# A change to a kernel

A Trainium2 kernel in Tile. Each change is traced through the code before it is run; then its result is given, and at the end why.

## The reference

~~~python
import math
import jax, jax.numpy as jnp
from jax import lax
import numpy as np
D_MODEL = 2048
BATCH = 1
SEQ = 512
DEPTH = 1
CHUNK = 64
GDN_HEAD_DIM = 128
GDN_WIDTH = D_MODEL // 2
GDN_HEADS = GDN_WIDTH // GDN_HEAD_DIM
SC_WIDTH = D_MODEL - GDN_WIDTH
GDN_CONV = 4
SC_CONV = 3
FFN_CONV = 3
N_MEM = 256
XATTN_HEADS = 4
XATTN_HEAD_DIM = D_MODEL // XATTN_HEADS
D_FF = ((8 * D_MODEL // 3 + 255) // 256) * 256
N_MIX_IN = 4 * GDN_WIDTH + 2 * GDN_HEADS + 3 * SC_WIDTH
EPS = 1e-6
kernel_name = 'hybrid_gdn_shortconv_memxattn_convffn'
def rmsnorm(x, w):
    xf = x.astype(jnp.float32)
    y = xf * lax.rsqrt(jnp.mean(xf * xf, axis=-1, keepdims=True) + EPS)
    return (y * w.astype(jnp.float32)).astype(x.dtype)
def l2norm(x):
    return x * lax.rsqrt(jnp.sum(x * x, axis=-1, keepdims=True) + EPS)
def causal_dwconv(x, w):
    K = w.shape[0]
    S = x.shape[1]
    w = w.astype(x.dtype)
    xp = jnp.pad(x, ((0, 0), (K - 1, 0), (0, 0)))
    y = xp[:, 0:S] * w[0]
    for j in range(1, K):
        y = y + xp[:, j:j + S] * w[j]
    return y
def gated_delta_rule(q, k, v, g, beta):
    Bsz, S, H, DK = q.shape
    DV = v.shape[-1]
    N = S // CHUNK
    def to_chunks(t):
        t = t.reshape((Bsz, N, CHUNK, H) + t.shape[3:])
        return jnp.moveaxis(t, 3, 1)
    q, k, v, g, beta = (to_chunks(t) for t in (q, k, v, g, beta))
    q = q * (DK ** -0.5)
    g = jnp.cumsum(g, axis=-1)
    causal = jnp.tril(jnp.ones((CHUNK, CHUNK), dtype=bool))
    strict = jnp.tril(jnp.ones((CHUNK, CHUNK), dtype=bool), k=-1)
    decay = jnp.exp(jnp.where(causal, g[..., :, None] - g[..., None, :], -jnp.inf))
    k_beta = k * beta[..., None]
    a_strict = jnp.where(strict, jnp.einsum('bhncd,bhnmd->bhncm', k_beta, k) * decay, 0.0)
    eye = jnp.eye(CHUNK, dtype=jnp.float32)
    rhs = jnp.concatenate([v * beta[..., None], k_beta * jnp.exp(g)[..., None]], axis=-1)
    sol = lax.linalg.triangular_solve(eye + a_strict, rhs, left_side=True, lower=True,
                                      unit_diagonal=True)
    u, w = sol[..., :DV], sol[..., DV:]
    attn = jnp.einsum('bhncd,bhnmd->bhncm', q, k) * decay
    q_dec = q * jnp.exp(g)[..., None]
    g_last = g[..., -1]
    k_dec = k * jnp.exp(g_last[..., None] - g)[..., None]
    def step(state, xs):
        q_i, k_i, u_i, w_i, attn_i, gl_i = xs
        v_new = u_i - jnp.einsum('bhcd,bhde->bhce', w_i, state)
        o_i = (jnp.einsum('bhcd,bhde->bhce', q_i, state)
               + jnp.einsum('bhcm,bhme->bhce', attn_i, v_new))
        state = (state * jnp.exp(gl_i)[..., None, None]
                 + jnp.einsum('bhcd,bhce->bhde', k_i, v_new))
        return state, o_i
    xs = tuple(jnp.moveaxis(t, 2, 0) for t in (q_dec, k_dec, u, w, attn, g_last))
    state0 = jnp.zeros((Bsz, H, DK, DV), jnp.float32)
    _, o = lax.scan(step, state0, xs)
    return jnp.transpose(o, (1, 0, 3, 2, 4)).reshape(Bsz, S, H, DV)
def gdn_group(proj, conv_w, a_log, dt_bias, out_gain):
    Bsz, S, _ = proj.shape
    W, H, Dh = GDN_WIDTH, GDN_HEADS, GDN_HEAD_DIM
    qkv = jax.nn.silu(causal_dwconv(proj[..., :3 * W], conv_w)).astype(jnp.float32)
    q = l2norm(qkv[..., :W].reshape(Bsz, S, H, Dh))
    k = l2norm(qkv[..., W:2 * W].reshape(Bsz, S, H, Dh))
    v = qkv[..., 2 * W:].reshape(Bsz, S, H, Dh)
    z = proj[..., 3 * W:4 * W].reshape(Bsz, S, H, Dh)
    b_raw = proj[..., 4 * W:4 * W + H].astype(jnp.float32)
    a_raw = proj[..., 4 * W + H:4 * W + 2 * H].astype(jnp.float32)
    beta = jax.nn.sigmoid(b_raw)
    g = -jnp.exp(a_log.astype(jnp.float32)) * jax.nn.softplus(a_raw + dt_bias.astype(jnp.float32))
    o = gated_delta_rule(q, k, v, g, beta)
    o = rmsnorm(o, out_gain).astype(proj.dtype) * jax.nn.silu(z)
    return o.reshape(Bsz, S, W)
def shortconv_group(proj, conv_w):
    off = 4 * GDN_WIDTH + 2 * GDN_HEADS
    b_gate = proj[..., off:off + SC_WIDTH]
    c_gate = proj[..., off + SC_WIDTH:off + 2 * SC_WIDTH]
    h = proj[..., off + 2 * SC_WIDTH:off + 3 * SC_WIDTH]
    return b_gate * causal_dwconv(c_gate * h, conv_w)
def memory_xattn(h, mem_n, w_q, w_k, w_v, w_o):
    Bsz, S, _ = h.shape
    q = (h @ w_q).reshape(Bsz, S, XATTN_HEADS, XATTN_HEAD_DIM)
    k = (mem_n @ w_k).reshape(Bsz, N_MEM, XATTN_HEADS, XATTN_HEAD_DIM)
    v = (mem_n @ w_v).reshape(Bsz, N_MEM, XATTN_HEADS, XATTN_HEAD_DIM)
    s = jnp.einsum('bshd,bmhd->bhsm', q, k).astype(jnp.float32) * (XATTN_HEAD_DIM ** -0.5)
    p = jax.nn.softmax(s, axis=-1).astype(v.dtype)
    o = jnp.einsum('bhsm,bmhd->bshd', p, v).reshape(Bsz, S, D_MODEL)
    return o @ w_o
def conv_ffn(h, w_up, conv_w, w_down):
    u = causal_dwconv(h @ w_up, conv_w)
    gate, up = u[..., :D_FF], u[..., D_FF:]
    return (jax.nn.silu(gate) * up) @ w_down
def setup_inputs(seed: int = 0) -> dict:
    key = jax.random.key(seed)
    ks = jax.random.split(key, 24)
    L, D = DEPTH, D_MODEL
    out_scale = (3 * DEPTH) ** -0.5
    def normal(k, shape, std):
        return jax.random.normal(k, shape, jnp.float32) * std
    def gain(k, shape):
        return 1.0 + normal(k, shape, 0.02)
    dt = jnp.exp(jax.random.uniform(ks[6], (L, GDN_HEADS), jnp.float32,
                                    math.log(1e-3), math.log(1e-1)))
    return {
        'x': normal(ks[0], (BATCH, SEQ, D), 1.0),
        'mem': normal(ks[1], (BATCH, N_MEM, D), 1.0),
        'mix_norm': gain(ks[2], (L, D)),
        'w_mix_in': normal(ks[3], (L, D, N_MIX_IN), D ** -0.5),
        'gdn_conv': normal(ks[4], (L, GDN_CONV, 3 * GDN_WIDTH), GDN_CONV ** -0.5),
        'gdn_a_log': jnp.log(jax.random.uniform(ks[5], (L, GDN_HEADS), jnp.float32, 1.0, 16.0)),
        'gdn_dt_bias': dt + jnp.log(-jnp.expm1(-dt)),
        'gdn_out_norm': gain(ks[7], (L, GDN_HEAD_DIM)),
        'sc_conv': normal(ks[8], (L, SC_CONV, SC_WIDTH), SC_CONV ** -0.5),
        'w_mix_out': normal(ks[9], (L, D, D), D ** -0.5 * out_scale),
        'xattn_norm': gain(ks[10], (L, D)),
        'mem_norm': gain(ks[11], (L, D)),
        'w_xq': normal(ks[12], (L, D, D), D ** -0.5),
        'w_xk': normal(ks[13], (L, D, D), D ** -0.5),
        'w_xv': normal(ks[14], (L, D, D), D ** -0.5),
        'w_xo': normal(ks[15], (L, D, D), D ** -0.5 * out_scale),
        'ffn_norm': gain(ks[16], (L, D)),
        'w_ffn_up': normal(ks[17], (L, D, 2 * D_FF), D ** -0.5),
        'ffn_conv': normal(ks[18], (L, FFN_CONV, 2 * D_FF), FFN_CONV ** -0.5),
        'w_ffn_down': normal(ks[19], (L, D_FF, D), D_FF ** -0.5 * out_scale),
        'final_norm': gain(ks[20], (D,)),
    }
def reference(x, mem, mix_norm, w_mix_in, gdn_conv, gdn_a_log, gdn_dt_bias, gdn_out_norm,
              sc_conv, w_mix_out, xattn_norm, mem_norm, w_xq, w_xk, w_xv, w_xo,
              ffn_norm, w_ffn_up, ffn_conv, w_ffn_down, final_norm):
    for l in range(DEPTH):
        h = rmsnorm(x, mix_norm[l])
        proj = h @ w_mix_in[l]
        y_gdn = gdn_group(proj, gdn_conv[l], gdn_a_log[l], gdn_dt_bias[l], gdn_out_norm[l])
        y_sc = shortconv_group(proj, sc_conv[l])
        x = x + jnp.concatenate([y_gdn, y_sc], axis=-1) @ w_mix_out[l]
        h = rmsnorm(x, xattn_norm[l])
        mem_n = rmsnorm(mem, mem_norm[l])
        x = x + memory_xattn(h, mem_n, w_xq[l], w_xk[l], w_xv[l], w_xo[l])
        h = rmsnorm(x, ffn_norm[l])
        x = x + conv_ffn(h, w_ffn_up[l], ffn_conv[l], w_ffn_down[l])
    return rmsnorm(x, final_norm)
_drawn_inputs = setup_inputs
def setup_inputs(seed=0):
    import zlib
    import numpy as np
    out = dict(_drawn_inputs(seed))
    spreads = {}
    factors = {'mix_norm': 3.627,
     'gdn_out_norm': 24.706,
     'xattn_norm': 8.0,
     'mem_norm': 8.0,
     'ffn_norm': 21.286,
     'final_norm': 8.252}
    for name, (base, spread) in spreads.items():
        noise = np.random.default_rng([zlib.crc32(name.encode()), seed]).standard_normal(out[name].shape)
        drawn = base * np.exp(spread * noise) if base else spread * noise
        out[name] = __import__('jax').numpy.asarray(drawn.astype(out[name].dtype))
    for name, factor in factors.items():
        out[name] = (out[name] * factor).astype(out[name].dtype)
    return out
~~~

## The kernel

This version passes the check below.

~~~python
from contextlib import ExitStack
import numpy as np
import concourse.bass as bass
import concourse.tile as tile
from concourse import mybir
from concourse._compat import with_exitstack
F32 = mybir.dt.float32
F32R = mybir.dt.float32r
AF = mybir.ActivationFunctionType
ALU = mybir.AluOpType
AX = mybir.AxisListType
P = 128
S = 512
D = 2048
KT = D // P
H = 8
NMEM = 256
XH = 4
XD = D // XH
DFF = 5632
NF = DFF // P
FC = 4
EPS = 1e-6
NEG = -1.0e30
B = 32
NB = P // B
G = 8
CB = B // G
C_MIXN, C_XN, C_MEMN, C_FFNN, C_FINN = 0, 16, 32, 48, 64
C_GCONV = 80
C_SCONV = C_GCONV + 24 * 4
C_FCONV = C_SCONV + 8 * 3
C_GAIN = C_FCONV + 88 * 3
C_ALOG = C_GAIN + 1
C_DTB = C_ALOG + 8
NCOL = C_DTB + 8
M_ID, M_U, M_ADDU, M_STRU, M_BLK = range(5)
NMASK = 5
def masks():
    r = np.arange(P)
    row, col = r[:, None], r[None, :]
    out = np.zeros((P, NMASK, P), np.float32)
    out[:, M_ID] = row == col
    out[:, M_U] = row <= col
    out[:, M_ADDU] = np.where(row <= col, 0.0, NEG)
    out[:, M_STRU] = row < col
    out[:, M_BLK] = row // B == col // B
    return out
def identities():
    out = np.zeros((4 * NB, G, CB, B), np.float32)
    for c in range(B):
        out[:, c // CB, c % CB, c] = 1.0
    return out.reshape(P, CB, B)
@with_exitstack
def trunk(ctx: ExitStack, tc: tile.TileContext, g):
    nc = tc.nc
    cpool = ctx.enter_context(tc.tile_pool(name="cpool", bufs=1))
    tp = ctx.enter_context(tc.tile_pool(name="tp", bufs=66))
    wp = ctx.enter_context(tc.tile_pool(name="wp", bufs=4))
    sp = ctx.enter_context(tc.tile_pool(name="sp", bufs=2))
    psm = ctx.enter_context(tc.tile_pool(name="psm", bufs=3, space=bass.MemoryType.PSUM))
    psg = ctx.enter_context(tc.tile_pool(name="psg", bufs=5, space=bass.MemoryType.PSUM))
    dpool = ctx.enter_context(tc.tile_pool(name="dpool", bufs=1, space=bass.MemoryType.DRAM))
    wk_d = dpool.tile([KT, P, XH * NMEM], F32, tag="wk_d", name="wk_d")
    mo_d = dpool.tile([2 * XH, P, D], F32, tag="mo_d", name="mo_d")
    x1_d = dpool.tile([KT, P, S], F32, tag="x1_d", name="x1_d")
    nd_d = [dpool.tile([4, NB, B, B], F32, tag=f"nd_d{i}", name=f"nd_d{i}") for i in range(2)]
    xd_d = [dpool.tile([4, NB, B, B], F32, tag=f"xd_d{i}", name=f"xd_d{i}") for i in range(2)]
    y_d = dpool.tile([H, P, S], F32, tag="y_d", name="y_d")
    gc_d = dpool.tile([4, H, P], F32, tag="gc_d", name="gc_d")
    uid = [0]
    def nm(s):
        uid[0] += 1
        return f"{s}_{uid[0]}"
    def T(s, dt=F32):
        return tp.tile([P, S], dt, tag="t", name=nm(s))
    def PM(s="pm"):
        return psm.tile([P, S], F32, tag="pm", name=nm(s))
    def PG(s="pg"):
        return psg.tile([P, S], F32, tag="pg", name=nm(s))
    def v4(ap):
        return ap.rearrange("p (j c) -> p j c", j=4)
    def f(ap):
        return ap.bitcast(F32)
    def bc(ap, n):
        return ap.unsqueeze(2).broadcast_to([P, ap.shape[1], n])
    cols = cpool.tile([P, NCOL], F32, tag="cols", name="cols")
    nc.sync.dma_start(cols, g["cols"])
    mk = cpool.tile([P, NMASK, P], F32, tag="mk", name="mk")
    ones = cpool.tile([P, P], F32, tag="ones", name="ones")
    nc.vector.memset(ones, 1.0)
    onesr = cpool.tile([P, P], F32R, tag="onesr", name="onesr")
    nc.vector.tensor_copy(onesr, ones)
    def col(c, n=1):
        return cols[:, c : c + n]
    def mrep(i):
        return mk[:, i : i + 1, :].broadcast_to([P, 4, P])
    cst = cpool.tile([P, 4], F32, tag="cst", name="cst")
    nc.vector.memset(cst[:, 0:1], EPS)
    nc.scalar.copy(cst[:, 2:3], cst[:, 0:1])
    nc.vector.memset(cst[:, 1:2], 128.0 * EPS * 4.0 * EPS)
    hgain = cpool.tile([P, 1], F32, tag="hgain", name="hgain")
    nc.vector.tensor_scalar(hgain, col(C_GAIN), 0.5, None, op0=ALU.mult)
    def wpiece(src):
        st = wp.tile([P, 1024], F32, tag="wst", name=nm("wst"), bufs=3)
        shape = list(src.shape)
        stv = st
        if len(shape) == 3:
            stv = st.rearrange("p (a b) -> p a b", a=shape[1])
        nc.sync.dma_start(stv, src)
        hi = wp.tile([P, 1024], F32R, tag="whi", name=nm("whi"))
        lo = wp.tile([P, 1024], F32R, tag="wlo", name=nm("wlo"))
        nc.scalar.copy(hi, st)
        nc.vector.tensor_tensor(lo, st, f(hi), op=ALU.subtract)
        return hi, lo
    def split(t, s):
        th, tl = T(s + "h", F32R), T(s + "l", F32R)
        nc.scalar.copy(th, t)
        nc.vector.tensor_tensor(tl, t, f(th), op=ALU.subtract)
        return th, tl
    def mm3(ps, wh, wl, xh, xl, first, last):
        nc.tensor.matmul(ps, wh, xh, start=first, stop=False)
        nc.tensor.matmul(ps, wh, xl, start=False, stop=False)
        nc.tensor.matmul(ps, wl, xh, start=False, stop=last)
    def proj(src, xs, ps, kt=KT, per=8, ready=None):
        for i in range(kt // per):
            hi, lo = ready[i] if ready else wpiece(src(i))
            for k in range(per):
                kk = i * per + k
                xh, xl = xs[kk]
                mm3(ps, hi[:, k * P : (k + 1) * P], lo[:, k * P : (k + 1) * P], xh, xl, kk == 0, kk == kt - 1)
    clock = [0.0]
    chains = []
    def weave(chain, wait):
        chains.append([chain, clock[0] + wait])
    def tick(cost):
        clock[0] += cost
        for c in list(chains):
            if c[1] <= clock[0]:
                held = next(c[0], None)
                if held is None:
                    chains.remove(c)
                else:
                    clock[0] += held[0]
                    c[1] = clock[0] + held[1]
    tiles = []
    for h in range(H):
        tiles += [4 * h + t for t in range(4)]
    for i in range(8):
        tiles += [32 + t * 8 + i for t in (1, 2, 0)]
    order = [(t, i) for t in tiles for i in range(2)]
    ahead = []
    def wproj(ps, xs):
        for i in range(2):
            while order and len(ahead) < 2:
                ahead.append(wpiece(g["w_mix"][order.pop(0)]))
            hi, lo = ahead.pop(0)
            for k in range(8):
                kk = i * 8 + k
                mm3(ps, hi[:, k * P : (k + 1) * P], lo[:, k * P : (k + 1) * P], *xs[kk], kk == 0, kk == KT - 1)
                tick(0.65)
    def rsqrt(ms, ps, scale, bias):
        n = ms.shape[1]
        def tmp(s2):
            if n >= 256:
                return T(s2)[:, :n]
            return sp.tile([P, n], F32, tag=f"rs{n}{s2}", name=nm(s2))
        y = tmp("rsy")
        nc.scalar.activation(y, ps, AF.Ln, scale=scale, bias=bias)
        nc.scalar.activation(y, y, AF.Exp, scale=-0.5)
        t = tmp("rst")
        nc.vector.tensor_tensor(t, y, y, op=ALU.mult)
        nc.vector.scalar_tensor_tensor(t, t, -0.5, ms, op0=ALU.mult, op1=ALU.mult)
        nc.vector.scalar_tensor_tensor(y, t, 1.5, y, op0=ALU.add, op1=ALU.mult)
        return y
    def rstd(ps, ms):
        nc.vector.tensor_scalar(ms, ps, 1.0 / D, EPS, op0=ALU.mult, op1=ALU.add)
        return rsqrt(ms, ps, 1.0 / D, cst[:, 0:1])
    def rstd_rows(accs):
        n = accs[0].shape[1]
        ps = PM("psn")[:, :n]
        for i, acc in enumerate(accs):
            nc.tensor.matmul(ps, ones, acc, start=i == 0, stop=i == len(accs) - 1)
        return rstd(ps, T("ms")[:, :n])
    def add_squares(acc, x, first):
        if first:
            nc.scalar.activation(acc, x, AF.Square)
        else:
            sq = T("sq")[:, : x.shape[1]]
            nc.scalar.activation(sq, x, AF.Square)
            nc.gpsimd.tensor_tensor(acc, acc, sq, op=ALU.add)
    macc = cpool.tile([P, S], F32, tag="macc", name="macc")
    mws, m2s = [], []
    early = {}
    for i in range(KT // 2):
        m2 = T("mem")
        nc.scalar.dma_start(m2.rearrange("p (k m) -> p k m", k=2), g["mem"][2 * i : 2 * i + 2].rearrange("k p m -> p k m"))
        m2s.append(m2)
    with tc.manual_schedule(engines={mybir.EngineType.Activation, mybir.EngineType.DVE, mybir.EngineType.SP}):
        for i in range(KT // 2):
            if i in (0, 2):
                early[0, i // 2] = wpiece(g["w_xk"][0, i // 2])
            mh, ml = T("mwh", F32R), T("mwl", F32R)
            for k in range(2):
                sl = slice(k * NMEM, (k + 1) * NMEM)
                c = col(C_MEMN + 2 * i + k)
                nc.scalar.activation(mh[:, sl], m2s[i][:, sl], AF.Identity, scale=c)
                nc.vector.scalar_tensor_tensor(ml[:, sl], m2s[i][:, sl], c, f(mh)[:, sl], op0=ALU.mult, op1=ALU.subtract)
                mws.append((mh[:, sl], ml[:, sl]))
    rmem = cpool.tile([P, 2, NMEM], F32, tag="rmem", name="rmem")
    def mem_norm():
        for i in range(KT // 2):
            add_squares(macc, m2s[i], i == 0)
        rmem_t = rstd_rows([macc[:, :NMEM], macc[:, NMEM:]])
        for k in range(2):
            nc.vector.tensor_copy(rmem[:, k, :], rmem_t)
    def mem_proj(w, then=None):
        out = []
        for n2 in range(KT // 2):
            ps = PM("psk")
            for q in range(2):
                first = [early[0, i] for i in range(2)] if then and n2 == 0 and q == 0 else None
                proj(lambda i: w[2 * n2 + q, i], mws, ps[:, q * NMEM : (q + 1) * NMEM], ready=first)
            if then and n2 == 0:
                then()
            t = T("kt")
            nc.vector.tensor_tensor(t.rearrange("p (q m) -> p q m", q=2), ps.rearrange("p (q m) -> p q m", q=2), rmem, op=ALU.mult)
            th, tl = T("kth", F32R), T("ktl", F32R)
            nc.scalar.copy(th, t)
            nc.vector.tensor_tensor(tl, t, f(th), op=ALU.subtract)
            for q in range(2):
                out.append((th[:, q * NMEM : (q + 1) * NMEM], tl[:, q * NMEM : (q + 1) * NMEM]))
        return out
    kts = mem_proj(g["w_xk"], mem_norm)
    nc.sync.dma_start(mk, g["masks"])
    ident = mk[:, M_ID, :]
    idb = cpool.tile([P, CB, B], F32, tag="idb", name="idb")
    nc.sync.dma_start(idb, g["idb"])
    xacc = cpool.tile([P, S], F32, tag="xacc", name="xacc")
    xts = []
    for i in range(KT):
        xt = T("x0")
        nc.gpsimd.dma_start(xt, g["x"][i])
        add_squares(xacc, xt, i == 0)
        xts.append(xt)
        wkt = [T("wka"), T("wkb")]
        for q in range(2):
            hi, lo = wpiece(g["w_xq"][i, q])
            ps = PG("pswk")
            for hh in range(2):
                for k in range(4):
                    kk = (2 * q + hh) * 4 + k
                    kl = hh * 4 + k
                    mm3(ps[:, hh * NMEM : (hh + 1) * NMEM], hi[:, kl * P : (kl + 1) * P], lo[:, kl * P : (kl + 1) * P], kts[kk][0], kts[kk][1], k == 0, k == 3)
            nc.scalar.activation(wkt[q], ps, AF.Identity, scale=col(C_XN + i))
            nc.scalar.dma_start(wk_d[i][:, q * S : (q + 1) * S], wkt[q])
    vts = mem_proj(g["w_xv"])
    NG = 2 * H
    wba = T("wba")[:, : KT * NG].rearrange("p (k n) -> p k n", k=KT)
    nc.sync.dma_start(wba, g["w_ba"])
    wb = T("wbs", F32R).rearrange("p (k n) -> p k n", k=KT)
    nc.scalar.copy(wb[:, :, 0:NG], wba)
    nc.vector.tensor_tensor(wb[:, :, NG:], wba, f(wb[:, :, 0:NG]), op=ALU.subtract)
    r0 = rstd_rows([xacc])
    hs = []
    for hd in range(XH):
        for ng in range(4):
            while len(hs) < min(KT, (hd * 4 + ng + 1) * KT // 13 + 1):
                i = len(hs)
                nc.vector.scalar_tensor_tensor(xts[i], xts[i], col(C_MIXN + i), r0, op0=ALU.mult, op1=ALU.mult)
                hs.append(split(xts[i], "h"))
            pss = [PG("psmo") for _ in range(2)]
            for q in range(2):
                hi, lo = wpiece(g["w_xo"][hd, ng, q])
                for mt in range(2):
                    for k in range(2):
                        kk = q * 2 + k
                        vh, vl = vts[hd * 4 + kk]
                        msl = slice(mt * P, (mt + 1) * P)
                        wsl = slice(k * S, (k + 1) * S)
                        nc.tensor.matmul(pss[mt], vh[:, msl], hi[:, wsl], start=kk == 0, stop=False)
                        nc.tensor.matmul(pss[mt], vh[:, msl], lo[:, wsl], start=False, stop=False)
                        nc.tensor.matmul(pss[mt], vl[:, msl], hi[:, wsl], start=False, stop=kk == 3)
            for mt in range(2):
                mt_t = T("mo")
                nc.scalar.copy(mt_t, pss[mt])
                nc.scalar.dma_start(mo_d[2 * hd + mt][:, ng * S : (ng + 1) * S], mt_t)
    def C32(s):
        return cpool.tile([P, 4, H], F32, tag=s, name=s)
    def rep4(ap):
        return ap.unsqueeze(1).broadcast_to([P, 4, H])
    beta, gr, tmp1 = C32("beta"), C32("gr"), C32("tmp1")
    gc, gl, kd, egl = C32("gc"), C32("gl"), C32("kd"), C32("egl")
    def gates(ps):
        rows = T("rows")[: 4 * H]
        nc.scalar.copy(rows, ps[: 4 * H])
        yield 0, 1.5
        pst = PG("psbt")
        for j in range(4):
            nc.tensor.transpose(pst[:, j * 4 * H : (j + 1) * 4 * H], rows[:, j * P : (j + 1) * P], ident[: 4 * H, : 4 * H])
        bat2 = cpool.tile([P, 4, 4 * H], F32, tag="bat2", name="bat2")
        nc.vector.tensor_copy(bat2, pst[:, : 16 * H].rearrange("p (j n) -> p j n", j=4))
        bat = cpool.tile([P, 4, 2 * H], F32, tag="bat", name="bat")
        nc.vector.tensor_tensor(bat, bat2[:, :, : 2 * H], bat2[:, :, 2 * H :], op=ALU.add)
        nc.scalar.activation(beta, bat[:, :, 0:8], AF.Exp, scale=-1.0)
        nc.vector.tensor_scalar(beta, beta, 1.0, None, op0=ALU.add)
        nc.vector.reciprocal(beta, beta)
        nc.vector.tensor_tensor(gr, bat[:, :, 8:16], rep4(col(C_DTB, 8)), op=ALU.add)
        nc.vector.scalar_tensor_tensor(tmp1, gr, -1.0, gr, op0=ALU.mult, op1=ALU.max)
        nc.scalar.activation(tmp1, tmp1, AF.Exp, scale=-1.0)
        nc.scalar.activation(tmp1, tmp1, AF.Ln, bias=1.0)
        nc.vector.scalar_tensor_tensor(gr, gr, 0.0, tmp1, op0=ALU.max, op1=ALU.add)
        na = cpool.tile([P, H], F32, tag="na", name="na")
        nc.scalar.activation(na, col(C_ALOG, 8), AF.Exp)
        nc.vector.scalar_tensor_tensor(gr, gr, -1.0, rep4(na), op0=ALU.mult, op1=ALU.mult)
        yield 0.9, 8.0
        psc = PG("psgc")
        gr2 = gr.rearrange("p j h -> p (j h)")
        nc.tensor.matmul(psc[:, 0:32], mk[:, M_U, :], gr2, start=True, stop=True)
        nc.tensor.matmul(psc[:, 32:64], ones, gr2, start=True, stop=True)
        nc.vector.tensor_copy(gc.rearrange("p j h -> p (j h)"), psc[:, 0:32])
        nc.vector.tensor_copy(gl.rearrange("p j h -> p (j h)"), psc[:, 32:64])
        nc.vector.tensor_tensor(kd, gl, gc, op=ALU.subtract)
        nc.scalar.activation(kd, kd, AF.Exp)
        nc.scalar.activation(egl, gl, AF.Exp)
        yield 0.9, 1.5
        psg_t = PG("psgt")
        nc.tensor.transpose(psg_t[0:32, 0:P], gc.rearrange("p j h -> p (j h)"), ident)
        gct = cpool.tile([32, P], F32, tag="gct", name="gct")
        nc.scalar.copy(gct, psg_t[0:32, 0:P])
        nc.gpsimd.dma_start(gc_d.rearrange("j h c -> (j h) c"), gct)
        yield 0.2, 0
    psba = PM("psba")
    for k in range(KT):
        nc.tensor.matmul(psba[: 2 * NG], wb[:, k], hs[k][0], start=k == 0, stop=False)
        nc.tensor.matmul(psba[:NG], wb[:, k, 0:NG], hs[k][1], start=False, stop=k == KT - 1)
    weave(gates(psba), 0)
    def conv(ps, acc, c, taps):
        nc.scalar.activation(acc, ps, AF.Identity, scale=col(c + taps - 1))
        for i in range(1, taps):
            nc.vector.scalar_tensor_tensor(acc[:, i:], ps[:, : S - i], col(c + taps - 1 - i), acc[:, i:], op0=ALU.mult, op1=ALU.add)
    ys = [None] * KT
    def qkvz(h):
        out = []
        for t in range(3):
            ps = PM("psq")
            wproj(ps, hs)
            acc = T("cv")
            conv(ps, acc, C_GCONV + (t * 8 + h) * 4, 4)
            th = T("th")
            nc.scalar.activation(th, acc, AF.Tanh, scale=0.5)
            nc.vector.scalar_tensor_tensor(acc, th, 1.0, acc, op0=ALU.add, op1=ALU.mult)
            out.append(acc)
        z = T("z")
        weave(delta(h, *out, z), 6.0)
        ps = PM("psz")
        wproj(ps, hs)
        nc.scalar.activation(z, ps, AF.Tanh, scale=0.5)
        nc.vector.scalar_tensor_tensor(z, z, 1.0, ps, op0=ALU.add, op1=ALU.mult)
    def four(ps, lhs, rhs):
        for j in range(4):
            nc.tensor.matmul(v4(ps)[:, j], lhs(j), rhs(j), start=True, stop=True)
    def delta(h, q, k, v, z):
        q4, k4, v4_ = v4(q), v4(k), v4(v)
        gb = T("gb")
        nc.gpsimd.dma_start(v4(gb), gc_d[:, h, :].unsqueeze(0).broadcast_to([P, 4, P]))
        dt = T("dt")
        for j in range(4):
            nc.vector.scalar_tensor_tensor(v4(dt)[:, j], v4(gb)[:, j], gc[:, j, h : h + 1], mk[:, M_ADDU, :], op0=ALU.subtract, op1=ALU.add)
        nc.scalar.activation(dt, dt, AF.Exp)
        qd, ke = T("qd"), gb
        nc.scalar.activation(ke, gb, AF.Exp)
        nc.gpsimd.tensor_tensor(qd, ke, q, op=ALU.mult)
        nc.gpsimd.tensor_tensor(ke, ke, k, op=ALU.mult)
        dts = T("dts")
        nc.gpsimd.tensor_tensor(v4(dts), v4(dt), mrep(M_STRU), op=ALU.mult)
        pst = PG("pskt")
        for j in range(4):
            nc.tensor.transpose(v4(pst)[:, j], k4[:, j], ident)
        psk = PG("pskk")
        four(psk, lambda j: k4[:, j], lambda j: k4[:, j])
        yield 1.4, 1.0
        ss = sp.tile([P, 4], F32, tag="ss", name=nm("ss"))
        junk = T("junk")
        for j in range(4):
            nc.scalar.activation(v4(junk)[:, j], v4(pst)[:, j], AF.Square, accum_out=ss[:, j : j + 1])
        nc.vector.tensor_scalar(ss, ss, 4.0 * EPS, None, op0=ALU.add)
        bk = sp.tile([P, 4], F32, tag="bk", name=nm("bk"))
        nc.vector.reciprocal(bk, ss)
        nc.vector.tensor_tensor(bk, bk, beta[:, :, h], op=ALU.mult)
        nk = sp.tile([P, 4], F32, tag="nk", name=nm("nk"))
        nc.scalar.activation(nk, ss, AF.Ln, scale=0.25)
        nc.scalar.activation(nk, nk, AF.Exp, scale=0.5)
        kx = T("kx")
        nc.vector.tensor_tensor(v4(kx), v4(pst), bc(kd[:, :, h], P), op=ALU.mult)
        nt = T("nt")
        for j in range(4):
            nc.vector.scalar_tensor_tensor(v4(nt)[:, j], v4(psk)[:, j], bk[:, j : j + 1], v4(dts)[:, j], op0=ALU.mult, op1=ALU.mult)
        psq = PG("pskq")
        four(psq, lambda j: k4[:, j], lambda j: q4[:, j])
        psv = PG("psvt")
        for j in range(4):
            nc.tensor.transpose(v4(psv)[:, j], v4_[:, j], ident)
        nc.vector.tensor_tensor(dt, psq, dt, op=ALU.mult)
        at = dt
        nc.vector.tensor_tensor(v4(v), v4(psv), bc(nk, P), op=ALU.mult)
        yield 1.4, 2.5
        nd = T("nd")
        nc.vector.tensor_tensor(v4(nd), v4(nt), mrep(M_BLK), op=ALU.mult)
        ndc = T("ndc")[:, : 4 * B].rearrange("p (j c) -> p j c", j=4)
        nc.vector.tensor_reduce(ndc, v4(nd).rearrange("p j (b c) -> p j c b", c=B), axis=AX.X, op=ALU.add)
        nc.sync.dma_start(nd_d[h % 2].rearrange("j b r c -> (b r) j c"), ndc)
        ab = []
        for i in range(2):
            t = T("ab")
            src = nd_d[h % 2][:, :, i * B // 2 : (i + 1) * B // 2, :].rearrange("j b r c -> (j b) (r c)")
            nc.sync.dma_start(t, src.unsqueeze(1).broadcast_to([4 * NB, G, B * B // 2]))
            ab.append(t.rearrange("p (r c) -> p r c", c=B))
        x = T("xb")[:, : CB * B].rearrange("p (c r) -> p c r", c=CB)
        nc.gpsimd.tensor_copy(x, idb)
        tm = T("tm")
        yield 0, 12.0
        for m in range(B - 1):
            r = B - 1 - m
            t = tm[:, : r * CB].rearrange("p (c i) -> p c i", c=CB)
            am = ab[m // (B // 2)][:, m % (B // 2), m + 1 :].unsqueeze(1).broadcast_to([P, CB, r])
            nc.vector.tensor_tensor(t, am, x[:, :, m : m + 1].broadcast_to([P, CB, r]), op=ALU.mult)
            nc.vector.tensor_tensor(x[:, :, m + 1 :], x[:, :, m + 1 :], t, op=ALU.subtract)
            if m % 3 == 2:
                yield 0, 2.5
        nc.sync.dma_start(xd_d[h % 2].rearrange("j b (g c) r -> (j b g) c r", g=G), x)
        xd = T("xd")[:, : 4 * B].rearrange("p (j r) -> p j r", j=4)
        nc.sync.dma_start(xd, xd_d[h % 2].rearrange("j b c r -> (b c) j r"))
        pt = T("pt")
        blk = mk[:, M_BLK, :].rearrange("p (b c) -> p b c", c=B).unsqueeze(1).broadcast_to([P, 4, NB, B])
        nc.vector.tensor_tensor(v4(pt).rearrange("p j (b c) -> p j b c", c=B), xd.unsqueeze(2).broadcast_to([P, 4, NB, B]), blk, op=ALU.mult)
        yield 0, 12.5
        psa = PG("psa")
        for j in range(4):
            nc.tensor.transpose(v4(psa)[:, j], v4(pt)[:, j], ident)
        bt = T("bt")
        nc.scalar.copy(bt, psa)
        yield 0.5, 4.5
        for s in (32, 64):
            pairs = [(slice(2 * i * s, (2 * i + 1) * s), slice((2 * i + 1) * s, (2 * i + 2) * s)) for i in range(P // (2 * s))]
            ps1 = PG("ps1")
            ww = T("ww")
            for ev, od in pairs:
                for j in range(4):
                    nc.tensor.matmul(v4(ps1)[od, j, ev], v4(nt)[ev, j, od], v4(bt)[ev, j, ev], start=True, stop=True)
                nc.scalar.copy(v4(ww)[od, :, ev], v4(ps1)[od, :, ev])
            yield 0.5, 2.8
            ps2 = PG("ps2")
            for ev, od in pairs:
                for j in range(4):
                    nc.tensor.matmul(v4(ps2)[ev, j, od], v4(ww)[od, j, ev], v4(pt)[od, j, od], start=True, stop=True)
            if s == 32:
                ev, od = pairs[0]
                for j in range(4):
                    nc.tensor.matmul(v4(ps2)[od, j, ev], v4(pt)[od, j, od], v4(ww)[od, j, ev], start=True, stop=True)
                nc.vector.tensor_tensor(v4(bt)[od, :, ev], v4(bt)[od, :, ev], v4(ps2)[od, :, ev], op=ALU.subtract)
            for ev, od in pairs:
                nc.vector.tensor_tensor(v4(pt)[ev, :, od], v4(pt)[ev, :, od], v4(ps2)[ev, :, od], op=ALU.subtract)
            yield 0.7, 2.8
        pso = PG("pso")
        st = None
        for j in range(4):
            r = v4(v)[:, j]
            if j:
                pr = PG("pr")
                nc.tensor.matmul(pr[:, :P], v4(ke)[:, j], st, start=True, stop=True)
                nc.vector.tensor_tensor(r, r, pr[:, :P], op=ALU.subtract)
                yield 0.3, 1.0
            pv = PG("pv")
            nc.tensor.matmul(pv[:, :P], v4(pt)[:, j], r, start=True, stop=True)
            vn = sp.tile([P, P], F32, tag="vn", name=nm("vn"))
            nc.scalar.activation(vn, pv[:, :P], AF.Identity, scale=bk[:, j : j + 1])
            yield 0.3, 1.2
            if j:
                nc.tensor.matmul(v4(pso)[:, j], st, v4(qd)[:, j], start=True, stop=False)
            nc.tensor.matmul(v4(pso)[:, j], vn, v4(at)[:, j], start=j == 0, stop=True)
            if j < 3:
                pss = PG("pss")
                nc.tensor.matmul(pss[:, :P], v4(kx)[:, j], vn, start=True, stop=True)
                sn = sp.tile([P, P], F32, tag="st", name=nm("st"))
                if j:
                    nc.vector.scalar_tensor_tensor(sn, st, egl[:, j, h : h + 1], pss[:, :P], op0=ALU.mult, op1=ALU.add)
                else:
                    nc.vector.tensor_copy(sn, pss[:, :P])
                st = sn
            yield 0.6, 1.2
        s1 = T("s1")
        nc.scalar.activation(q, q, AF.Square, scale=0.128)
        nc.scalar.activation(s1, pso, AF.Square)
        nc.gpsimd.tensor_tensor(s1, s1, q, op=ALU.add)
        sh, sl = split(s1, "sn")
        yield 0, 6.0
        psn = PG("psn")
        nc.tensor.matmul(psn, onesr, sh, start=True, stop=False)
        nc.tensor.matmul(psn, onesr, sl, start=False, stop=True)
        nc.scalar.activation(s1, psn, AF.Ln, bias=cst[:, 1:2], scale=1.0 / P)
        nc.scalar.activation(s1, s1, AF.Exp, scale=-0.5)
        y = T("y")
        nc.vector.scalar_tensor_tensor(y, pso, hgain, s1, op0=ALU.mult, op1=ALU.mult)
        nc.gpsimd.tensor_tensor(y, y, z, op=ALU.mult)
        nc.sync.dma_start(y_d[h], y)
        yield 0.5, 0
    for h in range(H):
        qkvz(h)
    for i in range(8):
        for t in (1, 2, 0):
            ps = PM("pssc")
            wproj(ps, hs)
            if t == 1:
                cg = T("cg")
                nc.scalar.copy(cg, ps)
            elif t == 2:
                nc.vector.tensor_tensor(cg, ps, cg, op=ALU.mult)
                y = T("ysc")
                c = C_SCONV + 3 * i
                nc.scalar.activation(y, cg, AF.Identity, scale=col(c + 2))
                for a in (1, 2):
                    nc.vector.scalar_tensor_tensor(y[:, a:], cg[:, : S - a], col(c + 2 - a), y[:, a:], op0=ALU.mult, op1=ALU.add)
            else:
                nc.vector.tensor_tensor(y, ps, y, op=ALU.mult)
        ys[8 + i] = y
    while chains:
        tick(1.0)
    for h in range(H):
        ys[h] = T("yg")
        nc.sync.dma_start(ys[h], y_d[h])
    yp = [split(y, "yp") for y in ys]
    acc1 = cpool.tile([P, S], F32, tag="macc", name="acc1")
    x1p = []
    for n in range(KT):
        ps = PM("psx1")
        proj(lambda i: g["w_mo"][n, i], yp, ps)
        x0 = T("x0r")
        nc.sync.dma_start(x0, g["x"][n])
        nc.vector.tensor_tensor(x0, ps, x0, op=ALU.add)
        nc.sync.dma_start(x1_d[n], x0)
        add_squares(acc1, x0, n == 0)
        x1p.append(split(x0, "x1"))
    rs1 = cpool.tile([P, 4], F32, tag="rs1", name="rs1")
    nrs = cpool.tile([P, 4], F32, tag="nrs", name="nrs")
    def att_norm():
        psr = PG("psr")
        for j in range(4):
            nc.tensor.matmul(psr[:, j : j + 1], acc1[:, j * P : (j + 1) * P], ones[:, 0:1], start=True, stop=True)
        ms4 = cpool.tile([P, 4], F32, tag="ms4", name="ms4")
        nc.vector.tensor_scalar(rs1, rstd(psr[:, 0:4], ms4), XD**-0.5, None, op0=ALU.mult)
        nc.vector.tensor_scalar(nrs, rs1, -1.0, None, op0=ALU.mult)
    pth = [T("pth", F32R) for _ in range(8)]
    ptl = [T("ptl", F32R) for _ in range(8)]
    probs = []
    def turn():
        while probs:
            j, gq, pr = probs.pop(0)
            pt4 = PG("ppt")
            for a in range(4):
                nc.tensor.transpose(v4(pt4)[:, a], v4(pr)[:, a], ident)
            for a in range(4):
                dst = slice(j * P, (j + 1) * P)
                nc.scalar.copy(pth[4 * gq + a][:, dst], v4(pt4)[:, a])
                nc.vector.tensor_tensor(ptl[4 * gq + a][:, dst], v4(pt4)[:, a], f(pth[4 * gq + a])[:, dst], op=ALU.subtract)
    for half in range(2):
        for gq in range(2):
            pss = [(PG if gq else PM)("pss") for _ in range(2)]
            for kp in range(KT // 2):
                hi, lo = wpiece(wk_d[2 * kp : 2 * kp + 2, :, gq * S : (gq + 1) * S].rearrange("k p m -> p k m"))
                for tq in range(2):
                    tsl = slice((2 * half + tq) * P, (2 * half + tq + 1) * P)
                    for k in range(2):
                        kk = 2 * kp + k
                        xh, xl = x1p[kk]
                        wsl = slice(k * S, (k + 1) * S)
                        nc.tensor.matmul(pss[tq], xh[:, tsl], hi[:, wsl], start=kk == 0, stop=False)
                        nc.tensor.matmul(pss[tq], xh[:, tsl], lo[:, wsl], start=False, stop=False)
                        nc.tensor.matmul(pss[tq], xl[:, tsl], hi[:, wsl], start=False, stop=kk == KT - 1)
            turn()
            if half == 0 and gq == 0:
                att_norm()
            for tq in range(2):
                j = 2 * half + tq
                s3 = pss[tq].rearrange("p (h m) -> p h m", h=2)
                mx = sp.tile([P, 2], F32, tag="mx", name=nm("mx"))
                nc.vector.tensor_reduce(mx, s3, axis=AX.X, op=ALU.max)
                nc.vector.tensor_scalar(mx, mx, nrs[:, j : j + 1], None, op0=ALU.mult)
                pr = T("pr")
                p3 = pr.rearrange("p (h m) -> p h m", h=2)
                sm = sp.tile([P, 2], F32, tag="sm", name=nm("sm"))
                for hh in range(2):
                    nc.scalar.activation(p3[:, hh], s3[:, hh], AF.Exp, bias=mx[:, hh : hh + 1], scale=rs1[:, j : j + 1], accum_out=sm[:, hh : hh + 1])
                nc.vector.reciprocal(sm, sm)
                nc.vector.tensor_tensor(p3, p3, bc(sm, NMEM), op=ALU.mult)
                probs.append((j, gq, pr))
    pp = list(zip(pth, ptl))
    acc2 = cpool.tile([P, S], F32, tag="xacc", name="acc2")
    x2, x2p = [], []
    x2s = []
    def out_proj(n, part):
        if part == 0:
            x2s.append((PM("psx2"), *wpiece(mo_d[:, :, n * P : (n + 1) * P].rearrange("k p n -> p k n"))))
        ps, hi, lo = x2s[n]
        for k in range(4 * part, 4 * part + 4):
            mm3(ps, hi[:, k * P : (k + 1) * P], lo[:, k * P : (k + 1) * P], *pp[k], k == 0, k == 7)
    for n in range(2):
        out_proj(n, 0)
    turn()
    for n in range(KT):
        if n >= 2:
            out_proj(n, 0)
        out_proj(n, 1)
        ps = x2s[n][0]
        x1 = T("x2")
        nc.sync.dma_start(x1, x1_d[n])
        nc.vector.tensor_tensor(x1, ps, x1, op=ALU.add)
        add_squares(acc2, x1, n == 0)
        th, tl = T("x2h", F32R), T("x2l", F32R)
        c = col(C_FFNN + n)
        nc.scalar.activation(th, x1, AF.Identity, scale=c)
        nc.vector.scalar_tensor_tensor(tl, x1, c, f(th), op0=ALU.mult, op1=ALU.subtract)
        x2.append(x1)
        x2p.append((th, tl))
    r2 = []
    acc3 = cpool.tile([P, S], F32, tag="macc", name="acc3")
    def ffn_up(c):
        out = []
        for i in range(FC * c, FC * c + FC):
            us = []
            for t in (i, NF + i):
                ps = PM("psu")
                proj(lambda i2: g["w_up"][t, i2], x2p, ps)
                if not r2:
                    r2.append(rstd_rows([acc2]))
                u = T("u")
                nc.vector.tensor_tensor(u, ps, r2[0], op=ALU.mult)
                cv = T("ucv")
                cc = C_FCONV + 3 * t
                nc.scalar.activation(cv, u, AF.Identity, scale=col(cc + 2))
                for a in (1, 2):
                    nc.vector.scalar_tensor_tensor(cv[:, a:], u[:, : S - a], col(cc + 2 - a), cv[:, a:], op0=ALU.mult, op1=ALU.add)
                us.append(cv)
            nc.scalar.activation(us[0], us[0], AF.Silu)
            nc.vector.tensor_tensor(us[0], us[0], us[1], op=ALU.mult)
            out.append(split(us[0], "hd"))
        return out
    def ffn_down(c, hid):
        for n2 in range(KT // 2):
            hi, lo = wpiece(g["w_dn"][c, n2])
            for q in range(2):
                n = 2 * n2 + q
                ps = PG("psd")
                for k in range(FC):
                    o = k * 2 * P + q * P
                    mm3(ps, hi[:, o : o + P], lo[:, o : o + P], hid[k][0], hid[k][1], k == 0, k == FC - 1)
                nc.vector.tensor_tensor(x2[n], ps, x2[n], op=ALU.add)
    def ffn_down_last(c, hid):
        S2 = S // 2
        for half in range(2):
            ts = slice(half * S2, (half + 1) * S2)
            for n2 in range(KT // 2):
                hi, lo = wpiece(g["w_dn"][c, n2])
                for q in range(2):
                    n = 2 * n2 + q
                    ps = PG("psd")[:, :S2]
                    for k in range(FC):
                        o = k * 2 * P + q * P
                        mm3(ps, hi[:, o : o + P], lo[:, o : o + P], hid[k][0][:, ts], hid[k][1][:, ts], k == 0, k == FC - 1)
                    xn = x2[n][:, ts]
                    nc.vector.tensor_tensor(xn, ps, xn, op=ALU.add)
                    if n == KT - 1:
                        last = T("sq")[:, :S2]
                        nc.scalar.activation(last, xn, AF.Square)
                    else:
                        add_squares(acc3[:, ts], xn, n == 0)
            r3 = rstd_rows([acc3[:, ts], last])
            if half == 0:
                nc.scalar.activation(cst[:, 3:4], r3[:, 0:1], AF.Ln)
            for n in range(KT):
                if n % 2 == 0:
                    o2 = T("o")
                o = o2[:, (n % 2) * S2 : (n % 2 + 1) * S2]
                xn = x2[n][:, ts]
                c2 = col(C_FINN + n)
                if n in (1, 4, 7, 9, 12, 14):
                    nc.scalar.activation(xn, xn, AF.Identity, scale=c2)
                    nc.gpsimd.tensor_tensor(o, xn, r3, op=ALU.mult)
                else:
                    nc.vector.scalar_tensor_tensor(o, xn, c2, r3, op0=ALU.mult, op1=ALU.mult)
                if n % 2:
                    nc.sync.dma_start(g["out"][n - 1 : n + 1, :, ts].rearrange("k p s -> p k s"), o2.rearrange("p (k s) -> p k s", k=2))
    prev = None
    for c in range(NF // FC):
        hid = ffn_up(c)
        if prev is not None:
            ffn_down(c - 1, prev)
        prev = hid
    ffn_down_last(NF // FC - 1, prev)
def kernel(**inputs):
    import concourse.bacc as bacc
    from concourse.bass_utils import run_bass_kernel_spmd
    a = {k: np.asarray(v) for k, v in inputs.items()}
    W = 1024
    def tiles(w):
        n = w.shape[1] // P
        return np.ascontiguousarray(w.reshape(2, 8, P, n, P).transpose(3, 0, 2, 1, 4)).reshape(n, 2, P, 1024)
    wm = a["w_mix_in"][0]
    order = []
    for h in range(H):
        for t in range(4):
            order.append(wm[:, t * W + h * P : t * W + (h + 1) * P])
    order.append(wm[:, 4 * W + 2 * H :])
    w_mix = tiles(np.concatenate(order, axis=1))
    def vec(v):
        return v.reshape(-1, P).T
    def taps(w):
        return w.reshape(w.shape[0], -1, P).transpose(2, 1, 0).reshape(P, -1)
    cols = np.concatenate(
        [vec(a["mix_norm"][0]), vec(a["xattn_norm"][0]), vec(a["mem_norm"][0]), vec(a["ffn_norm"][0]), vec(a["final_norm"]),
         taps(a["gdn_conv"][0]), taps(a["sc_conv"][0]), taps(a["ffn_conv"][0]), vec(a["gdn_out_norm"][0]),
         np.broadcast_to(a["gdn_a_log"][0], (P, H)), np.broadcast_to(a["gdn_dt_bias"][0], (P, H))], axis=1)
    arrays = {
        "x": np.ascontiguousarray(a["x"][0].T).reshape(KT, P, S),
        "mem": np.ascontiguousarray(a["mem"][0].T).reshape(KT, P, NMEM),
        "cols": np.ascontiguousarray(cols),
        "masks": masks(),
        "idb": identities(),
        "w_mix": w_mix,
        "w_ba": np.ascontiguousarray(wm[:, 4 * W : 4 * W + 2 * H].reshape(KT, P, 2 * H).transpose(1, 0, 2)),
        "w_mo": tiles(a["w_mix_out"][0]),
        "w_xk": tiles(a["w_xk"][0]),
        "w_xv": tiles(a["w_xv"][0]),
        "w_xq": np.ascontiguousarray(a["w_xq"][0].reshape(KT, P, 2, 8, P).transpose(0, 2, 4, 3, 1)).reshape(KT, 2, P, 1024),
        "w_xo": np.ascontiguousarray(a["w_xo"][0].reshape(XH, 2, 2, P, 4, S).transpose(0, 4, 1, 3, 2, 5)).reshape(XH, 4, 2, P, 1024),
        "w_up": tiles(a["w_ffn_up"][0]),
        "w_dn": np.ascontiguousarray(a["w_ffn_down"][0].reshape(NF // FC, FC, P, KT // 2, 2 * P).transpose(0, 3, 2, 1, 4)).reshape(NF // FC, KT // 2, P, 1024),
    }
    nc = bacc.Bacc("TRN2", target_bir_lowering=False, num_devices=1)
    g = {n: nc.dram_tensor(f"in_{n}", v.shape, F32, kind="ExternalInput").ap() for n, v in arrays.items()}
    g["out"] = nc.dram_tensor("out_x", (KT, P, S), F32, kind="ExternalOutput").ap()
    with tile.TileContext(nc) as tc:
        trunk(tc, g)
    r = run_bass_kernel_spmd(nc, [{f"in_{n}": v for n, v in arrays.items()}], core_ids=[0])
    out = r.results[0]["out_x"]
    return np.ascontiguousarray(out.reshape(D, S).T).reshape(1, S, D)
~~~

## The check

Each version is built for the chip and then run in the instruction-level simulator with its race detector on. The run must end, and the outputs must be finite and agree with the reference within bounds. A version can fail by a data race, a semaphore race, a deadlock, NaN or inf, wrong values, a read of memory that it has not written, or a refusal by the build. The simulator fills memory that was never written with NaN and refuses most reads of bytes that still belong to an earlier tile. Tile gives a tile its slot at its first write; tiles of one tag take their slots in the order in which the code first writes them, while other ready work may be reordered; a deadlock over slots is found when the kernel is built. The race detector takes semaphore waits and drains, with what follows from them, as order. Queue order serves between TensorE's matmuls and transposes, except in the row-tile case below; on another engine it does not order a compute instruction's write after an earlier compute instruction's read, whatever the distance. It also counts as data races, when nothing orders them, two engines on one PSUM bank and 32-partition quadrant, reads included; two matmuls from different row tiles of one tiling mode into one bank and quadrant; and two Pool instructions in which different Q7 cores both read or both write the same 16 partitions, the cores being counted from each operand's start partition. A wait on an engine's compute instruction covers its earlier compute instructions. Most reads of SBUF or PSUM bytes last written under another tensor's name are refused, padding included.

## Change 1, to the kernel above

~~~diff
--- before.py
+++ after.py
@@ -351,8 +351,11 @@
             nc.scalar.activation(th, acc, AF.Tanh, scale=0.5)
             nc.vector.scalar_tensor_tensor(acc, th, 1.0, acc, op0=ALU.add, op1=ALU.mult)
             out.append(acc)
+            if t == (0 if h else 2):
+                gb = T("gb")
+                nc.gpsimd.dma_start(v4(gb), gc_d[:, h, :].unsqueeze(0).broadcast_to([P, 4, P]))
         z = T("z")
-        weave(delta(h, *out, z), 6.0)
+        weave(delta(h, *out, z, gb), 6.0)
         ps = PM("psz")
         wproj(ps, hs)
         nc.scalar.activation(z, ps, AF.Tanh, scale=0.5)
@@ -360,10 +363,8 @@
     def four(ps, lhs, rhs):
         for j in range(4):
             nc.tensor.matmul(v4(ps)[:, j], lhs(j), rhs(j), start=True, stop=True)
-    def delta(h, q, k, v, z):
+    def delta(h, q, k, v, z, gb):
         q4, k4, v4_ = v4(q), v4(k), v4(v)
-        gb = T("gb")
-        nc.gpsimd.dma_start(v4(gb), gc_d[:, h, :].unsqueeze(0).broadcast_to([P, 4, P]))
         dt = T("dt")
         for j in range(4):
             nc.vector.scalar_tensor_tensor(v4(dt)[:, j], v4(gb)[:, j], gc[:, j, h : h + 1], mk[:, M_ADDU, :], op0=ALU.subtract, op1=ALU.add)
@@ -379,7 +380,7 @@
             nc.tensor.transpose(v4(pst)[:, j], k4[:, j], ident)
         psk = PG("pskk")
         four(psk, lambda j: k4[:, j], lambda j: k4[:, j])
-        yield 1.4, 1.0
+        yield 1.4, 2.5
         ss = sp.tile([P, 4], F32, tag="ss", name=nm("ss"))
         junk = T("junk")
         for j in range(4):
@@ -434,13 +435,13 @@
         pt = T("pt")
         blk = mk[:, M_BLK, :].rearrange("p (b c) -> p b c", c=B).unsqueeze(1).broadcast_to([P, 4, NB, B])
         nc.vector.tensor_tensor(v4(pt).rearrange("p j (b c) -> p j b c", c=B), xd.unsqueeze(2).broadcast_to([P, 4, NB, B]), blk, op=ALU.mult)
-        yield 0, 12.5
+        yield 0, 15.0
         psa = PG("psa")
         for j in range(4):
             nc.tensor.transpose(v4(psa)[:, j], v4(pt)[:, j], ident)
         bt = T("bt")
         nc.scalar.copy(bt, psa)
-        yield 0.5, 4.5
+        yield 0.5, 8.0
         for s in (32, 64):
             pairs = [(slice(2 * i * s, (2 * i + 1) * s), slice((2 * i + 1) * s, (2 * i + 2) * s)) for i in range(P // (2 * s))]
             ps1 = PG("ps1")
@@ -449,7 +450,7 @@
                 for j in range(4):
                     nc.tensor.matmul(v4(ps1)[od, j, ev], v4(nt)[ev, j, od], v4(bt)[ev, j, ev], start=True, stop=True)
                 nc.scalar.copy(v4(ww)[od, :, ev], v4(ps1)[od, :, ev])
-            yield 0.5, 2.8
+            yield 0.5, 4.0
             ps2 = PG("ps2")
             for ev, od in pairs:
                 for j in range(4):
@@ -461,7 +462,7 @@
                 nc.vector.tensor_tensor(v4(bt)[od, :, ev], v4(bt)[od, :, ev], v4(ps2)[od, :, ev], op=ALU.subtract)
             for ev, od in pairs:
                 nc.vector.tensor_tensor(v4(pt)[ev, :, od], v4(pt)[ev, :, od], v4(ps2)[ev, :, od], op=ALU.subtract)
-            yield 0.7, 2.8
+            yield 0.7, 4.0
         pso = PG("pso")
         st = None
         for j in range(4):
@@ -494,7 +495,7 @@
         nc.scalar.activation(s1, pso, AF.Square)
         nc.gpsimd.tensor_tensor(s1, s1, q, op=ALU.add)
         sh, sl = split(s1, "sn")
-        yield 0, 6.0
+        yield 0, 9.0
         psn = PG("psn")
         nc.tensor.matmul(psn, onesr, sh, start=True, stop=False)
         nc.tensor.matmul(psn, onesr, sl, start=False, stop=True)
~~~

### Trace

1. Hunks in order.
 - `qkvz`: a `T("gb")` tile (tag "t", 66 slots, [128,512] F32) is made and filled by a Pool-queue DMA from `gc_d[:, h, :]`, after t=0 for h≥1 and after t=2 for h=0. It is then passed to `delta`.
 - `delta`: takes `gb` as an argument and drops its own tile and DMA.
 - Yield waits: 1.0→2.5 after `pskk`, 12.5→15.0 before `psa`, 4.5→8.0 after `bt`, 2.8→4.0 after each `ps1` and `ps2` stage, 6.0→9.0 before `psn`. These touch no shapes. They alter the code order among chains, and so the order on tags "t", "pg", "bk", "vn", "st".

2. Names and shapes. Is `gb` always bound? t runs 0,1,2 and `t == (0 if h else 2)` holds once, so yes. `qkvz` has its own local per call and a generator binds arguments when created, so a later head cannot rebind it. The DMA is unchanged: `gc_d[:, h, :]` is [4,128], unsqueezed to [1,4,128] and broadcast to [128,4,128], matching `v4(gb)`. A repeated source is legal for a DMA.

3. Is `gc_d` written, in code order, before the first moved read? `weave(gates(psba), 0)` starts at clock 0 and each tick adds 0.65. Segment 1 runs at 0.65. Its wait of 1.5 puts segment 2 at about 2.6, costing 0.9. A wait of 8.0 puts segment 3 near 11.7, costing 0.9. A wait of 1.5 puts segment 4 near 14.5, where `nc.gpsimd.dma_start(gc_d..., gct)` is traced. The h=0 read follows three `wproj` calls, 48 ticks, beyond clock 31. The write is recorded first, so Tile makes the read wait on that DMA's semaphore. Had h=0 used t=0 (clock about 10.4), the read would have come too early; the conditional avoids that. For h≥1 the write is far back.

4. Chain timing with the new waits, rounded up to ticks, relative to a chain's weave: segment 1 at 6.5; segment 2 at 10.5; segment 3 at 14.5; solve from 26.9 to about 53; `psa` about 68.5; s=32 at 77.4 and 82.5; s=64 at 87.7 and 92.8; j=0 `pv` at 98; j=1 `pr` at 101.5; j=3 `pv` about 113; `s1` about 117; `y` about 126. A head costs 64 ticks = 41.6, plus chain costs: about 44.4 between weaves 0 and 1, 47 between 1 and 2, and about 52 when steady. So at most three chains overlap, since a fourth would need an age above about 143.

5. Do the "t" slots suffice? `hs` holds 32. A chain holds after segment 2: q, v, z, ke, qd, at, kx, nt = 8; during the solve it adds two `ab`, `x`, `tm`, making 12; in the s stages it holds those 8 plus pt, bt, ww = 11; in the recurrence 8; at the tail z, s1, sh, sl, then y = 5. Tight moment near clock 120: chain 2 solving (12), chain 1 about to enter the s stages (11 allowed), chain 0 in its tail (5), and head 3's q, th and the early gb (3). Sum 32+12+11+5+3 = 63 of 66. Near clock 106: chain 2 with 11, chain 1 with 9, chain 0 with 8, sum 60. In the short-convolution part, `cg` and the first `y` arrive after chain 5 ends, so they take the freed room. The early gb costs one slot and still fits, with 3 spare.

6. PSUM "pg", 5 slots. Across yields only `pst` and `psk` (ages 6.5 to 10.5) and `pso` (98 to 126) live. Two `pso` never overlap, since 28 is below the period. Worst: pst, psk and pso live, plus one of pr, pv or another stage's transient = 4. Room remains.

7. Tag "bk", 2 slots: does a long life break it? `bk` is written in segment 2 and last read by j=3's `nc.scalar.activation(vn, pv[:, :P], AF.Identity, scale=bk[...])`. bk(2) is traced near clock 44.4+47+10.5 ≈ 102; bk(0)'s last read is traced near 113. So bk(2)'s slot waits for reads later in the code. With the old waits the two met near 100, so the change opens this gap. Is there a cycle?

8. What bk(2) blocks: nt(2) (a "t" tile) and so later first writes on "t"; psk(2), which nt reads. What chain 0 needs until j=3: PG slots for pr, pv, pss, and "vn" and "st" tiles; no "t" tile before `s1`. psq(2) is released by `at`, psv(2) by `nk`, pst(2) by junk and kx; none needs bk. Chain 1 traces `psa` near 44.4+68.5 ≈ 113, perhaps just before that pv. Its input pt(1) is first written near 97 to 99, ahead of nt(2), so psa(1) can run, though its reader bt(1) sits behind nt(2). Held then: pso(0), psk(2), psa(1) = 3, leaving 2 for pv. Chain 1 is nowhere near the recurrence, so "vn" and "st" are not contested. The j=3 read proceeds, bk(0) is freed and nt(2) follows. No cycle.

9. The same for h=3: bk(3) falls near chain 1's age 47+51+10.5 ≈ 108, before bk(1)'s last read, and chain 2 traces psa just before that read. Later heads have 2×52+10.5 ≈ 115, close to the last read, so the same may hold there. The tags ss and nk are dead within segment 2.

10. DRAM scratch. `nd_d[h % 2]` and `xd_d[h % 2]` are reused two heads later: the use by chain 2 near age 14 meets chain 0 past age 100, after its reads at about 53. `gc_d` has only readers after its one write. Tile records these accesses either way.

11. Engines beside the new DMA: it sits on the Pool queue among multiplies. It writes a fresh slot, whose earlier owner is released through Tile's waits. `dt`, `ke` and `nc.scalar.activation(ke, gb, AF.Exp)` read it as before, under the same tile name. No matmul's flag or row tile changes, so the arithmetic is as it was.

12. Weighing. The riskiest new access is the early gb read for head 0, closed by the `(0 if h else 2)` choice against the gates chain's end near clock 14.5. The remaining risk is slot pressure: "t" at about 63 of 66, and bk(2) waiting on a read later in code, whose path needs only free PG, vn and st slots. The timing figures are hand estimates, so a deadlock is the residual fear. The expectation is that the check passes.

Verdict before the run: it passes the check (chance of passing: 83 in 100).

### Result

The version passed the check. It also gave the right result on a Trainium2 chip.

## Why change 1 passed

A near version produced NaN or inf:

~~~text
NonfiniteError: gc_d_83 has 65536 nan elements, 100%
~~~

From that version to this one:

~~~diff
--- before.py
+++ after.py
@@ -352,5 +352,5 @@
             nc.vector.scalar_tensor_tensor(acc, th, 1.0, acc, op0=ALU.add, op1=ALU.mult)
             out.append(acc)
-            if t == 0:
+            if t == (0 if h else 2):
                 gb = T("gb")
                 nc.gpsimd.dma_start(v4(gb), gc_d[:, h, :].unsqueeze(0).broadcast_to([P, 4, P]))
@@ -381,5 +381,5 @@
         psk = PG("pskk")
         four(psk, lambda j: k4[:, j], lambda j: k4[:, j])
-        yield 1.4, 1.0
+        yield 1.4, 2.5
         ss = sp.tile([P, 4], F32, tag="ss", name=nm("ss"))
         junk = T("junk")
@@ -436,5 +436,5 @@
         blk = mk[:, M_BLK, :].rearrange("p (b c) -> p b c", c=B).unsqueeze(1).broadcast_to([P, 4, NB, B])
         nc.vector.tensor_tensor(v4(pt).rearrange("p j (b c) -> p j b c", c=B), xd.unsqueeze(2).broadcast_to([P, 4, NB, B]), blk, op=ALU.mult)
-        yield 0, 12.5
+        yield 0, 15.0
         psa = PG("psa")
         for j in range(4):
@@ -442,5 +442,5 @@
         bt = T("bt")
         nc.scalar.copy(bt, psa)
-        yield 0.5, 4.5
+        yield 0.5, 8.0
         for s in (32, 64):
             pairs = [(slice(2 * i * s, (2 * i + 1) * s), slice((2 * i + 1) * s, (2 * i + 2) * s)) for i in range(P // (2 * s))]
@@ -451,5 +451,5 @@
                     nc.tensor.matmul(v4(ps1)[od, j, ev], v4(nt)[ev, j, od], v4(bt)[ev, j, ev], start=True, stop=True)
                 nc.scalar.copy(v4(ww)[od, :, ev], v4(ps1)[od, :, ev])
-            yield 0.5, 2.8
+            yield 0.5, 4.0
             ps2 = PG("ps2")
             for ev, od in pairs:
@@ -463,5 +463,5 @@
             for ev, od in pairs:
                 nc.vector.tensor_tensor(v4(pt)[ev, :, od], v4(pt)[ev, :, od], v4(ps2)[ev, :, od], op=ALU.subtract)
-            yield 0.7, 2.8
+            yield 0.7, 4.0
         pso = PG("pso")
         st = None
@@ -496,10 +496,9 @@
         nc.gpsimd.tensor_tensor(s1, s1, q, op=ALU.add)
         sh, sl = split(s1, "sn")
-        yield 0, 6.0
+        yield 0, 9.0
         psn = PG("psn")
         nc.tensor.matmul(psn, onesr, sh, start=True, stop=False)
         nc.tensor.matmul(psn, onesr, sl, start=False, stop=True)
-        nc.vector.tensor_scalar(s1, psn, 1.0 / P, 128.0 * EPS * 4.0 * EPS, op0=ALU.mult, op1=ALU.add)
-        nc.scalar.activation(s1, s1, AF.Ln)
+        nc.scalar.activation(s1, psn, AF.Ln, bias=cst[:, 1:2], scale=1.0 / P)
         nc.scalar.activation(s1, s1, AF.Exp, scale=-0.5)
         y = T("y")
~~~

The fragile place is the moved read of `gc_d` for head 0. `gc_d` is filled only in the last segment of `gates`, and `weave` and `tick` decide where that segment falls in code order. Tile can make a read wait only for a write already traced, so a read traced first has no producer.

The counts decide it. With ticks of 0.65 and the segment costs, `nc.gpsimd.dma_start(gc_d.rearrange("j h c -> (j h) c"), gct)` is traced at the 20th tick, clock 14.8. The first `wproj` ends at the 16th tick, clock 11.3, and the third at the 48th. `if t == (0 if h else 2):` puts head 0's read after the 48th; later heads may read after t=0.

The near version had `if t == 0:`, so head 0 read `gc_d` four ticks too early. Its message, `gc_d_83 has 65536 nan elements, 100%`, fits: `gc_d` holds 4 × 8 × 128 = 4096 values, while the broadcast read delivers 128 × 4 × 128 = 65536, all unwritten. The rule comes from the code's trace order and the simulator's NaN fill. In the kernel before the change, the read stood inside `delta`, woven after three `wproj` calls, which protected it. The other waits changed no operand, and the build found no slot cycle.

The trace in hindsight. The forecast was right. Step 3 decided it: it set the write's place in the `gates` chain against head 0's read and named the conditional as what prevents an early read.

Step 3's "clock about 10.4" is false: with segment 2's cost of 0.9 it is 11.3, still before the write.

Step 6's worst of 4 holds in code order: head 2's segment 2, near clock 102, traces the last reads of `pst` and `psk` (into `kx` and `nt`) before the first writes of `psq` and `psv`, so it adds no more to head 0's `pso` than two at a time.

The pass settles the doubts over "t" slots, the late release of `bk` and deadlock, which rested on approximate clock sums.

To carry over. When a read of a scratch tensor is hoisted in a kernel whose generator chains are interleaved by a cost clock, count the ticks to the producer's last segment and check that the first iteration's read is still traced after the write.
